# A change to a kernel

A Trainium2 kernel in Tile for eight cores. Each change is traced through the code before it is run; then its result is given, and at the end why.

## The inputs

From the reference program:

~~~python
D_MODEL = 2048
BATCH = 1
SEQ = 512
DEPTH = 2
NORM_EPS = 1e-6
BLOCK = 128
LRU_WIDTH = 1024
LRU_BLOCKS = 8
LRU_BLOCK_DIM = LRU_WIDTH // LRU_BLOCKS
CONV_WIDTH = 4
LRU_C = 8.0
SWA_Q_HEADS = 16
SWA_KV_HEADS = 2
SWA_HEAD_DIM = 64
SWA_GROUP = SWA_Q_HEADS // SWA_KV_HEADS
SWA_WIDTH = SWA_Q_HEADS * SWA_HEAD_DIM
SWA_KV_WIDTH = SWA_KV_HEADS * SWA_HEAD_DIM
WINDOW = 128
EVEN_SPLITS = [LRU_WIDTH, LRU_WIDTH, SWA_WIDTH, SWA_KV_WIDTH, SWA_KV_WIDTH, SWA_WIDTH]
EVEN_IN = sum(EVEN_SPLITS)
EVEN_MIX = LRU_WIDTH + SWA_WIDTH
MLA_HEADS = 8
MLA_Q_RANK = 768
MLA_KV_RANK = 512
MLA_NOPE = 128
MLA_ROPE = 64
MLA_V = 128
MLA_WIDTH = MLA_HEADS * MLA_V
ROPE_THETA = 10000.0
DIFF_HEADS = 8
DIFF_QK = 64
DIFF_V = 2 * DIFF_QK
DIFF_QK_WIDTH = DIFF_HEADS * 2 * DIFF_QK
DIFF_WIDTH = DIFF_HEADS * DIFF_V
DIFF_LAYER_IDX = 1
DIFF_LAMBDA_INIT = 0.8 - 0.6 * math.exp(-0.3 * DIFF_LAYER_IDX)
ODD_IN = sum(ODD_SPLITS)
ODD_MIX = MLA_WIDTH + DIFF_WIDTH
~~~

The reference program's inputs, by name, type and shape, before any split over the cores:

~~~text
x: bfloat16 [1, 512, 2048]
norm_gains: bfloat16 [2, 2048]
final_norm_gain: bfloat16 [2048]
l0_w_in: bfloat16 [2048, 4352]
l0_conv_w: bfloat16 [4, 1024]
l0_conv_b: bfloat16 [1024]
l0_gate_x_w: bfloat16 [8, 128, 128]
l0_gate_x_b: bfloat16 [8, 128]
l0_gate_a_w: bfloat16 [8, 128, 128]
l0_gate_a_b: bfloat16 [8, 128]
l0_lru_lambda: bfloat16 [1024]
l0_sinks: bfloat16 [16]
l0_w_out: bfloat16 [2048, 2048]
l1_w_in: bfloat16 [2048, 6464]
l1_q_norm: bfloat16 [768]
l1_w_uq: bfloat16 [768, 1536]
l1_kv_norm: bfloat16 [512]
l1_w_ukv: bfloat16 [512, 2048]
l1_lambda_q1: bfloat16 [64]
l1_lambda_k1: bfloat16 [64]
l1_lambda_q2: bfloat16 [64]
l1_lambda_k2: bfloat16 [64]
l1_subln: bfloat16 [128]
l1_w_out: bfloat16 [2048, 2048]
~~~

## The kernel

This version passes the check below. Parts that the changes do not touch are left out, as marked.

~~~python
import math
import ml_dtypes
import numpy as np
import concourse.bass as bass
from concourse import mybir
from concourse.replica_groups import get_cc_xor_peer_info
AL = mybir.AluOpType
AF = mybir.ActivationFunctionType
AX = mybir.AxisListType
BF = mybir.dt.bfloat16
F16 = mybir.dt.float16
F32 = mybir.dt.float32
I32 = mybir.dt.int32
ALLC = ("core_a", "core_b", "hbm")
LAMBDA_INIT = 0.8 - 0.6 * math.exp(-0.3)
NEG = -1e9
def input_shard_spec():
    return {
        "final_norm_gain": (ALLC,),
        "l0_conv_w": (None, ALLC),
        "l0_conv_b": (ALLC,),
        "l0_gate_x_w": (ALLC, None, None),
# ... lines 23 to 63 left out
def kernel(tc, ins, outs):
# ... lines 65 to 74 left out
    with tc.sbuf_pool(name="sb", bufs=1) as sb, tc.psum_pool(name="ps", bufs=1) as ps:
        def TB(shape, dt, name):
            return sb.tile(shape, dt, name=name)
        p0c = tc.sbuf_pool(name="p0", bufs=1)
        p0 = p0c.__enter__()
        def T0(shape, dt, name):
            return p0.tile(shape, dt, name=name)
        def PA(name, dt=F32):
            return ps.tile([128, 512], dt, name=name, tag="A", bufs=4)
        def PS(name, dt=F32):
            return ps.tile([128, 512 if dt == F32 else 1024], dt, name=name, tag="S", bufs=2)
        def PT(name, dt=F32):
            return ps.tile([128, 512 if dt == F32 else 1024], dt, name=name, tag="T", bufs=2)
# ... lines 88 to 102 left out
        def ldx(j):
            nc.sync.dma_start(xn[:, :, 256 * j:256 * j + 256], x_d[:, :, 256 * j:256 * j + 256])
# ... lines 105 to 119 left out
        wga = TB([128, 128], BF, "wga")
        nc.gpsimd.dma_start(wgx[:], ins["l0_gate_x_w"][0])
        nc.gpsimd.dma_start(wga[:], ins["l0_gate_a_w"][0])
        rows = TB([1, 1024], BF, "rows")
        nc.gpsimd.dma_start(rows[0:1, 160:162], ins["l0_sinks"][None, :])
        wlg = T0([128, 16, 128], BF, "wlg")
        nc.sync.dma_start(wlg[:], w0[:, :, bass.ds(pid * 128 + 1024, 128)])
        wsg = T0([128, 16, 128], BF, "wsg")
        nc.sync.dma_start(wsg[:], w0[:, :, bass.ds(pid * 128 + 3328, 128)])
        nc.sync.dma_start(rows[0:1, 0:96], ins["l1_q_norm"][None, :])
        nc.sync.dma_start(rows[0:1, 96:160], ins["l1_kv_norm"][None, :])
        nc.sync.dma_start(rows[0:1, 256:512], ins["final_norm_gain"][None, :])
        for i, n in enumerate(("l1_lambda_q1", "l1_lambda_k1", "l1_lambda_q2", "l1_lambda_k2")):
            nc.sync.dma_start(rows[0:1, 512 + 64 * i:576 + 64 * i], ins[n][None, :])
        xo = T0([128, 4, 256], BF, "xo")
        nc.sync.dma_start(xo[:], x_d[:, :, bass.ds(pid * 256, 256)])
        g1r = TB([2, 128], BF, "g1r")
        nc.sync.dma_start(g1r[:], ins["norm_gains"][1].rearrange("(r c) -> r c", c=128)[bass.ds(pid * 2, 2), :])
        wo0 = T0([128, 16, 256], BF, "wo0")
        nc.sync.dma_start(wo0[:], ins["l0_w_out"][:].rearrange("(k p) c -> p k c", p=128))
        wlat = TB([128, 16, 168], BF, "wlat")
        nc.sync.dma_start(wlat[:, :, 0:96], w1[:, :, bass.ds(pid * 96, 96)])
        nc.sync.dma_start(wlat[:, :, 96:160], w1[:, :, bass.ds(pid * 64 + 768, 64)])
        nc.sync.dma_start(wlat[:, :, 160:168], w1[:, :, bass.ds(pid * 8 + 1280, 8)])
        wl1 = {n: sb.tile([128, 16, 128], BF, name="w_" + n) for n in ("dq", "dk", "dv", "mg", "dg")}
        wl1_off = {"dq": 2368, "dk": 3392, "dv": 4416, "mg": 1344, "dg": 5440}
        wuq = TB([128, 6, 256], BF, "wuq")
        wukv = TB([128, 4, 256], BF, "wukv")
        wo1 = TB([128, 16, 256], BF, "wo1")
        sel = TB([96, 258], F16, "sel")
        def gated(dst, src, after):
            if after is not None:
                idx = tuple([slice(0, 1)] + [0] * (len(dst.shape) - 2) + [slice(0, 1)])
                nc.gpsimd.tensor_copy(dst[idx], after)
            nc.sync.dma_start(dst, src)
        def load_w1(n, after):
            gated(wl1[n][:], w1[:, :, bass.ds(pid * 128 + wl1_off[n], 128)], after)
        load_w1("dq", None)
        load_w1("dk", None)
        ya_all = TB([128, 8, 512], F16, "ya_all")
        yb_all = TB([128, 8, 512], F16, "yb_all")
# ... lines 161 to 166 left out
        yd_all = ya_all
        rcv = [hxf[t // 2][:, 2064 * (t % 2):2064 * (t % 2) + 2064].bitcast(F32).rearrange("p (r f) -> p r f", r=8) for t in range(4)]
        for h in hxf:
            nc.gpsimd.memset(h[:, 4096:4128], 0.0)
        identh = TB([128, 128], F16, "identh")
        onesf = TB([128, 128], F32, "onesf")
        onesb = TB([128, 128], BF, "onesb")
        mhalf = TB([128, 4], F32, "mhalf")
        p1_box = []
        def rsq(v, n, name, scale):
            vv = sb.tile([128, n], F32, name=name + "_v")
            nc.vector.tensor_scalar(vv[:], v, scale, 1e-6, op0=AL.mult, op1=AL.add)
            y = sb.tile([128, n], F32, name=name + "_y")
            nc.gpsimd.tensor_tensor(y[:], vv[:], mhalf[:, 0:n], op=AL.pow)
            return y
        def bcast_cols(col, name):
            hl = sb.tile([128, 2, 4], BF, name=name + "_hl")
            nc.gpsimd.tensor_copy(hl[:, 0, :], col)
            nc.gpsimd.tensor_tensor(hl[:, 1, :], col, hl[:, 0, :], op=AL.subtract)
            p = PT(name + "_p")
            for t in range(4):
                for e in range(2):
                    nc.tensor.matmul(p[:, 128 * t:128 * t + 128], lhsT=hl[:, e, t:t + 1].to_broadcast([128, 128]), rhs=identb, start=(e == 0), stop=(e == 1))
            r = (p1_box[0] if p1_box else sb).tile([128, 512], F32, name=name)
            nc.scalar.copy(r[:], p[:])
            return r
        with tc.manual_schedule(engines={mybir.EngineType.PE, mybir.EngineType.Pool}), tc.collective(
            replica_groups=groups,
            shared_outs=[t[:] for t in (ya_all, yb_all, hxf[0], hxf[1], ssq_all, gq, gkv, g3)],
            sems=20,
        ) as cc:
            sems = iter(cc.sems)
            def allgather(dst, src, pattern, **sizes):
                s = next(sems)
                inc = cc.remote_dma_broadcast_einops(dst, src, remote_sem=s, repeat=pattern, sizes=sizes or None)
                cc.wait_inc(s, inc, acquire=[dst])
            queue = []
            def push(cost, fn):
                queue.append((cost, fn))
            def fill(n):
                while queue and (n > 0 or queue[0][0] == 0):
                    c, fn = queue.pop(0)
                    fn()
                    n -= c
            def drain():
                fill(10 ** 6)
            def mm_t(dst, w, kt, rhs, st, sp):
                nc.tensor.matmul(dst[:], lhsT=w[:, kt, :], rhs=rhs, start=st, stop=sp)
            epsc = TB([128, 1], F32, "epsc")
            nc.vector.memset(epsc[:], 1e-6)
            nc.gpsimd.memset(mhalf[:], -0.5)
            nc.vector.memset(onesf[:], 1.0)
# ... lines 219 to 229 left out
            sp4 = TB([128, 2], F32, "sp4")
            nc.scalar.activation(sp4[:, 0:1], lamc[:], AF.Softplus, scale=-1.0)
            nc.scalar.activation(sqj[:, 0:1], sp4[:, 0:1], AF.Sqrt)
            nc.vector.tensor_scalar(sp4[:, 1:2], sp4[:, 0:1], -4.0, None, op0=AL.mult)
            nc.vector.tensor_scalar(sp4[:, 0:1], sp4[:, 0:1], 4.0, None, op0=AL.mult)
# ... lines 235 to 251 left out
            def zx(kt):
                mm_t(pzx, wx, kt, hT[:, kt, :], kt == 0, kt == 15)
# ... lines 254 to 289 left out
            inv0 = TB([128, 4], F32, "inv0")
            nc.scalar.activation(inv0[:], ss0[:], AF.Sqrt, bias=epsc[:, 0:1], scale=1.0 / 2048)
            r0 = TB([128, 4], F32, "r0")
            nc.vector.reciprocal(r0[:], inv0[:])
            pzkv, pzq = PA("pzkv"), PA("pzq")
            for t in range(4):
                for k4 in range(4):
                    def f(t=t, k4=k4):
                        for kt in range(4 * k4, 4 * k4 + 4):
                            nc.tensor.matmul(pzkv[:, 128 * t:128 * t + 128], lhsT=hT[:, kt, 128 * t:128 * t + 128], rhs=wkv[:, kt, :], start=(kt == 0), stop=(kt == 15))
                    push(1, f)
            kk = T0([128, 4, 128], F16, "kk")
            def kv_out():
                zkv = pzkv[:].rearrange("p (t c) -> p t c", t=4)
                r0b = r0[:].unsqueeze(2).to_broadcast([128, 4, 64])
                nc.vector.tensor_tensor(kk[:, :, 0:64], zkv[:, :, 0:64], r0b, op=AL.mult)
                nc.vector.tensor_tensor(vz[:, :, 0, 0:64], zkv[:, :, 64:128], r0b, op=AL.mult)
                nc.gpsimd.tensor_copy(kk[:, :, 64:128], kk[:, :, 0:64])
                nc.gpsimd.tensor_copy(vz[:, :, 1, 64:128], vz[:, :, 0, 0:64])
            push(0, kv_out)
            def k_tr():
                ktp = PT("ktp", F16)
                for t in range(4):
                    nc.tensor.transpose(ktp[:, 128 * t:128 * t + 128], kk[:, t, :], identh[:])
                nc.scalar.copy(kz[0:64, 0, :], ktp[0:64, 0:512])
                nc.vector.tensor_copy(kz[64:128, 1, :], ktp[64:128, 0:512])
            fill(7)
            rb0 = bcast_cols(r0[:], "rb0")
            nc.vector.tensor_tensor(xin[:, 3:515], pzx[:], rb0[:], op=AL.mult)
            nc.scalar.activation(sqj[:, 0:1], rb0[:, 0:1], AF.Tanh)
            qT = T0([128, 512], F16, "qT")
            for kt in range(16):
                push(1, lambda kt=kt: mm_t(pzq, wq, kt, hT[:, kt, :], kt == 0, kt == 15))
                if kt == 5:
                    push(1, k_tr)
            push(0, lambda: nc.vector.scalar_tensor_tensor(qT[:], pzq[:], 0.125, rb0[:], op0=AL.mult, op1=AL.mult))
            fill(7)
            pcv = PT("pcv")
            for i in range(4):
                nc.tensor.matmul(pcv[:], lhsT=cdg[:, i, :], rhs=xin[:, i:i + 512], start=(i == 0), stop=(i == 3))
            xc = T0([128, 512], F16, "xc")
            nc.scalar.activation(xc[:], pcv[:], AF.Identity, bias=prc[:, 20:21])
            fill(5)
            pgi, pgr = PA("pgi"), PA("pgr")
            nc.tensor.matmul(pgr[:], lhsT=wga[:], rhs=xc[:], start=True, stop=True)
            nc.tensor.matmul(pgi[:], lhsT=wgx[:], rhs=xc[:], start=True, stop=True)
            ti = T0([128, 512], F32, "ti")
            tr = T0([128, 512], F32, "tr")
            nc.scalar.activation(tr[:], pgr[:], AF.Tanh, bias=prc[:, 35:36], scale=0.5)
            la = T0([128, 512], F32, "la")
            lt = T0([128, 512], F32, "lt")
            nc.scalar.activation(la[:], tr[:], AF.Exp, bias=sp4[:, 1:2], scale=sp4[:, 1:2])
            nc.scalar.activation(lt[:], tr[:], AF.Tanh, bias=sp4[:, 0:1], scale=sp4[:, 0:1])
            nc.scalar.activation(ti[:], pgi[:], AF.Tanh, bias=prc[:, 34:35], scale=0.5)
            a2 = T0([128, 512], F32, "a2")
            nc.gpsimd.tensor_tensor(a2[:], la[:], la[:], op=AL.mult)
            nc.vector.scalar_tensor_tensor(a2[:], a2[:], 1.0, lt[:], op0=AL.add, op1=AL.mult)
            nc.scalar.activation(a2[:], a2[:], AF.Sqrt, scale=0.25)
            uu = T0([128, 512], F32, "uu")
            nc.vector.scalar_tensor_tensor(uu[:], ti[:], 1.0, xc[:], op0=AL.add, op1=AL.mult)
            nc.vector.tensor_tensor(uu[:], uu[:], a2[:], op=AL.mult)
            hh = T0([128, 512], F32, "hh")
            nc.vector.tensor_tensor_scan(hh[:], la[:], uu[:], 0.0, op0=AL.mult, op1=AL.add)
            drain()
            pzl, pzs = PA("pzl"), PA("pzs")
            gl, tl = T0([128, 512], F32, "gl"), T0([128, 512], F32, "tl")
            ya = T0([128, 512], F16, "ya")
            for kt in range(16):
                push(1, lambda kt=kt: mm_t(pzl, wlg, kt, hT[:, kt, :], kt == 0, kt == 15))
            def ya_out():
                nc.vector.tensor_tensor(gl[:], pzl[:], rb0[:], op=AL.mult)
                nc.scalar.activation(tl[:], gl[:], AF.Tanh, scale=0.5)
                nc.vector.scalar_tensor_tensor(gl[:], tl[:], 1.0, gl[:], op0=AL.add, op1=AL.mult)
                nc.vector.scalar_tensor_tensor(ya[:], hh[:], 0.5, gl[:], op0=AL.mult, op1=AL.mult)
                allgather(ya_all[:], ya[:], "R p f -> S p R f")
            push(0, ya_out)
            for kt in range(16):
                push(1, lambda kt=kt: mm_t(pzs, wsg, kt, hT[:, kt, :], kt == 0, kt == 15))
            gs, ts_ = lt, tr
            def gs_out():
                nc.vector.tensor_tensor(gs[:], pzs[:], rb0[:], op=AL.mult)
                nc.scalar.activation(ts_[:], gs[:], AF.Tanh, scale=0.5)
                nc.vector.scalar_tensor_tensor(gs[:], ts_[:], 1.0, gs[:], op0=AL.add, op1=AL.mult)
            push(0, gs_out)
            pw = T0([128, 4, 2, 256], F16, "pw")
            pwT = T0([128, 4, 4, 128], F16, "pwT")
# ... lines 376 to 395 left out
            def swa_tr(n):
                tpp = PT("tpp", F16)
                lo = 0 if n else 128
                for h in range(2):
                    for b in range(lo // 128, 2):
                        nc.tensor.transpose(tpp[:, 256 * h + 128 * b:256 * h + 128 * b + 128], pw[:, n, h, 128 * b:128 * b + 128], identh[:])
                if n:
                    nc.scalar.copy(pwT[:, n, :, :].rearrange("p a b -> p (a b)"), tpp[:, 0:512])
                else:
                    for h in range(2):
                        nc.vector.tensor_copy(pwT[:, n, 2 * h + 1, :], tpp[:, 256 * h + 128:256 * h + 256])
            def swa_pv(n):
                todo = [(h, b) for h in range(2) for b in range(0 if n else 1, 2)]
                for i, (h, b) in enumerate(todo):
                    nc.tensor.matmul(po[:, 128 * n:128 * n + 128], lhsT=vz[:, n - 1 + b, h, :], rhs=pwT[:, n, 2 * h + b, :], start=(i == 0), stop=(i == len(todo) - 1))
            px = {}
            def px_res(m):
                px[m] = PA("px%d" % m)
                for t in range(4):
                    nc.tensor.matmul(px[m][:, 128 * t:128 * t + 128], lhsT=xo[:, t, 128 * m:128 * m + 128], rhs=identb, start=(t == 0), stop=False)
            def px_a(m, r):
                nc.tensor.matmul(px[m][:], lhsT=wo0[:, r, 128 * m:128 * m + 128], rhs=ya_all[:, r, :], start=False, stop=False)
# ... lines 418 to 467 left out
            for m in range(2):
                for r in range(8):
                    nc.tensor.matmul(px[m][:], lhsT=wo0[:, 8 + r, 128 * m:128 * m + 128], rhs=yb_all[:, r, :], start=False, stop=(r == 7))
                nc.vector.scalar_tensor_tensor(h1[:, m, :], px[m][:], prc[:, 32 + m:33 + m], rb0[:], op0=AL.mult, op1=AL.mult)
                nc.scalar.activation(sq1[:, m, :], px[m][:], AF.Square)
                allgather(hx[m], h1[:, m, :], "R p f -> S p R f")
# ... lines 474 to 478 left out
            allgather(ssq_all[:], sqr[:], "R p f -> S (R p) f")
            load_w1("dg", h1[0:1, 1, 0:1])
            dkz = TB([128, 2, 512], F16, "dkz")
            nc.gpsimd.memset(dkz[:], 0.0)
# ... lines 483 to 486 left out
            def T1(shape, dt, name):
                return p1.tile(shape, dt, name=name)
# ... lines 489 to 493 left out
            def latd(t):
                return plat[t // 2][:, 168 * (t % 2):168 * (t % 2) + 168]
            def nat(m, r, dst, w, n, per):
                for t in range(4):
                    nc.tensor.matmul(dst(t), lhsT=hx[m][:, r, 128 * t:128 * t + 128], rhs=w[:, 2 * r + m, :n],
                                     start=(m == 0 and r == 0 and t % per == 0), stop=(m == 1 and r == 7 and t % per == per - 1))
            def tra(m, r, dst, w):
                mm_t(dst, w, 2 * r + m, hx[m][:, r, :], m == 0 and r == 0, m == 1 and r == 7)
            def lat_m(m):
                for r in range(8):
                    nat(m, r, latd, wlat, 168, 2)
            def dv_m(m, r):
                if m == 0 and r == 0:
                    pdv["p"] = PA("pdv")
                nat(m, r, lambda t: pdv["p"][:, 128 * t:128 * t + 128], wl1["dv"], 128, 4)
            sc_m = 192.0 ** -0.5
            lat_m(0)
            for r in range(8):
                tra(0, r, pdq, wl1["dq"])
            for r in range(8):
                tra(0, r, pdk, wl1["dk"])
            ps1 = PT("ps1")
            for t in range(4):
                nc.tensor.matmul(ps1[:, t:t + 1], lhsT=ssq_all[:, 128 * t:128 * t + 128], rhs=onesf[0:8, 0:1], start=True, stop=True)
            r1 = rsq(ps1[:, 0:4], 4, "nr1", 1.0 / 2048)
            r1s, r1h = T1([128, 4], F32, "r1s"), T1([128, 4], F32, "r1h")
            nc.gpsimd.tensor_tensor(r1s[:], r1[:], inv0[:], op=AL.mult)
            nc.gpsimd.tensor_scalar(r1h[:], r1s[:], 0.5, None, op0=AL.mult)
            lat_m(1)
            for r in range(4):
                tra(1, r, pdq, wl1["dq"])
            rb1 = bcast_cols(r1s[:], "rb1")
            for r in range(4, 8):
                tra(1, r, pdq, wl1["dq"])
            gated(wuq[:, :, 0:192], ins["l1_w_uq"][:].rearrange("(p t) c -> p t c", t=6), r1s[0:1, 1:2])
            gated(wukv[:], ins["l1_w_ukv"][:].rearrange("(p t) c -> p t c", t=4), r1s[0:1, 2:3])
            gated(csq[:], csq_d[:], r1s[0:1, 0:1])
            gated(tk[:], tk_d[:], r1s[0:1, 1:2])
            gated(sel[:], sel_d[:], r1s[0:1, 2:3])
            nc.gpsimd.tensor_copy(wuq[:, :, 192:224], wuq[:, :, 160:192])
            nc.gpsimd.tensor_copy(wuq[:, :, 224:256], wuq[:, :, 128:160])
            lath = T1([128, 4, 172], F16, "lath")
            lss = T1([128, 4, 2], F32, "lss")
            lsj = T1([128, 96], BF, "lsj")
            for t in range(4):
                nc.vector.scalar_tensor_tensor(lath[:, t, 0:160], latd(t)[:, 0:160], r1s[:, t:t + 1], gbc[:, 0:160], op0=AL.mult, op1=AL.mult)
            for t in range(4):
                nc.scalar.activation(lsj[:, 0:96], latd(t)[:, 0:96], AF.Square, scale=r1s[:, t:t + 1], accum_out=lss[:, t, 0:1])
                nc.scalar.activation(lsj[:, 0:64], latd(t)[:, 96:160], AF.Square, scale=r1s[:, t:t + 1], accum_out=lss[:, t, 1:2])
            for i in range(2):
                nc.vector.tensor_tensor(lath[:, 2 * i:2 * i + 2, 160:168], plat[i][:, 0:336].rearrange("p (t c) -> p t c", t=2)[:, :, 160:168],
                                        r1s[:, 2 * i:2 * i + 2].unsqueeze(2).to_broadcast([128, 2, 8]), op=AL.mult)
            lh = lath[:, :, 168:172].rearrange("p t (a b) -> p t a b", b=2)
            nc.vector.tensor_copy(lh[:, :, :, 0], lss[:])
# ... lines 548 to 557 left out
            for r in range(4, 8):
                tra(1, r, pdk, wl1["dk"])
            nc.vector.scalar_tensor_tensor(dqT[:], pdq[:], 0.125, rb1[:], op0=AL.mult, op1=AL.mult)
            for c in range(2):
                hs = slice(64 * c, 64 * c + 64)
                nc.vector.tensor_tensor(dkz[hs, c, :], pdk[hs, :], rb1[hs, :], op=AL.mult)
            dv = T1([128, 4, 128], F16, "dv")
            for m in range(2):
                for r in range(8):
                    push(1, lambda m=m, r=r: dv_m(m, r))
            push(0, lambda: nc.vector.tensor_tensor(dv[:], pdv["p"][:].rearrange("p (t c) -> p t c", t=4), r1s[:].unsqueeze(2).to_broadcast([128, 4, 128]), op=AL.mult))
            def lat_b():
                tplb = PT("tplb", F16)
                for t in range(4):
                    nc.tensor.transpose(tplb[0:76, 128 * t:128 * t + 128], lath[:, t, 96:172], identh[:])
                nc.scalar.copy(sB[:], tplb[0:76, 0:512])
                allgather(gkv[:], sB[0:64, :], "R (i t) s -> S (R i) t s", t=4)
                allgather(g3[:], sB[64:76, :], "R p s -> S (R p) s")
            pdg = PA("pdg")
            for m in range(2):
                for r in range(8):
                    push(1, lambda m=m, r=r: nat(m, r, lambda t: pdg[:, 128 * t:128 * t + 128], wl1["dg"], 128, 4))
            gd, td = T1([128, 4, 128], F32, "gd"), T1([128, 4, 128], F32, "td")
            def gd_out():
                for t in range(4):
                    nc.scalar.activation(td[:, t, :], pdg[:, 128 * t:128 * t + 128], AF.Tanh, scale=r1h[:, t:t + 1])
                nc.vector.scalar_tensor_tensor(gd[:], td[:], 1.0, pdg[:].rearrange("p (t c) -> p t c", t=4), op0=AL.add, op1=AL.mult)
            push(0, gd_out)
            pqn, pqr, pkn, pvm, pmg = {}, {}, {}, {}, {}
            qn, qr, kn, krT = (T1([128, 512], F16, n) for n in ("qn", "qr", "kn", "krT"))
            vm = T1([128, 4, 128], F16, "vm")
            rr = {}
            gm, tm = T1([128, 512], F32, "gm"), T1([128, 512], F32, "tm")
            def stats():
                psl = PT("psl")
                for t in range(4):
                    nc.tensor.matmul(psl[:, 2 * t:2 * t + 2], lhsT=g3[:, 128 * t:128 * t + 128], rhs=sel[:, 256:258], start=True, stop=True)
                lsv = T1([128, 2, 4], F32, "lsv")
                pslv = psl[:, 0:8].rearrange("p (t a) -> p t a", a=2)
                nc.vector.tensor_scalar(lsv[:, 0, :], pslv[:, :, 0], 1.0 / 768, 1e-6, op0=AL.mult, op1=AL.add)
                nc.vector.tensor_scalar(lsv[:, 1, :], pslv[:, :, 1], 1.0 / 512, 1e-6, op0=AL.mult, op1=AL.add)
                rr["rqk"] = T1([128, 8], F32, "rqk")
                nc.gpsimd.tensor_tensor(rr["rqk"][:, 4:8], lsv[:, 1, :], mhalf[:], op=AL.pow)
                nc.gpsimd.tensor_tensor(rr["rqk"][:, 0:4], lsv[:, 0, :], mhalf[:], op=AL.pow)
            def stats_b():
                rr["k"] = bcast_cols(rr["rqk"][:, 4:8], "rbk")
            krc = T1([96, 2, 512], F16, "krc")
            def kr_pre():
                nc.gpsimd.tensor_tensor(krc[:, 0, :], g3[:], tk[:, 0:512], op=AL.mult)
                nc.gpsimd.tensor_tensor(krc[:, 1, :], g3[:], tk[:, 512:1024], op=AL.mult)
            def kr():
                pkr = PT("pkr")
                nc.tensor.matmul(pkr[:], lhsT=sel[:, 0:128], rhs=krc[:, 0, :], start=True, stop=False)
                nc.tensor.matmul(pkr[:], lhsT=sel[:, 128:256], rhs=krc[:, 1, :], start=False, stop=True)
                nc.scalar.copy(krT[:], pkr[:])
            def up(box, name, w, c0, g, t, nt):
                if t == 0:
                    box["p"] = PA(name)
                nc.tensor.matmul(box["p"][:], lhsT=w[:, t, c0:c0 + 128], rhs=g[:, t, :], start=(t == 0), stop=(t == nt - 1))
            for t in range(6):
                push(1, lambda t=t: up(pqn, "pqn", wuq, 0, gq, t, 6))
            push(0, lambda: nc.scalar.mul(qn[:], pqn["p"][:], sc_m))
            for t in range(4):
                push(1, lambda t=t: up(pkn, "pkn", wukv, 0, gkv, t, 4))
            push(1, stats_b)
            push(0, lambda: nc.vector.tensor_tensor(kn[:], pkn["p"][:], rr["k"][:], op=AL.mult))
            for t in range(6):
                push(1, lambda t=t: up(pqr, "pqr", wuq, 128, gq, t, 6))
            push(0, lambda: nc.vector.scalar_tensor_tensor(qr[:], pqr["p"][:], sc_m, csq[:], op0=AL.mult, op1=AL.mult))
            push(1, kr)
            for m in range(2):
                for r in range(8):
                    def f(m=m, r=r):
                        if m == 0 and r == 0:
                            pmg["p"] = PA("pmg")
                        tra(m, r, pmg["p"], wl1["mg"])
                    push(1, f)
            def gm_out():
                nc.vector.tensor_tensor(gm[:], pmg["p"][:], rb1[:], op=AL.mult)
                nc.scalar.activation(tm[:], gm[:], AF.Tanh, scale=0.5)
                nc.vector.scalar_tensor_tensor(gm[:], tm[:], 1.0, gm[:], op0=AL.add, op1=AL.mult)
            push(0, gm_out)
            for s_ in range(4):
                def f(s_=s_):
                    if s_ == 0:
                        pvm["p"] = PA("pvm")
                    for t in range(4):
                        nc.tensor.matmul(pvm["p"][:, 128 * s_:128 * s_ + 128], lhsT=gkv[:, t, 128 * s_:128 * s_ + 128], rhs=wukv[:, t, 128:256], start=(t == 0), stop=(t == 3))
                push(1, f)
            push(0, lambda: nc.vector.tensor_tensor(vm[:], pvm["p"][:].rearrange("p (t c) -> p t c", t=4), rr["rqk"][:, 4:8].unsqueeze(2).to_broadcast([128, 4, 128]), op=AL.mult))
            pod = {}
            pd_ = T1([128, 2, 4, 512], F16, "pd_")
            std = T1([128, 4, 8], F32, "std")
            aT = T1([128, 4, 512], F16, "aT")
            od = T1([128, 4, 128], F32, "od")
            odq = T1([128, 128], F32, "odq")
            def diff_sc(i):
                n = 128 * (i + 1)
                sc2 = []
                for c in range(2):
                    sc = PS("scd")
                    sc2.append(sc)
                    nc.tensor.matmul(sc[:, 0:n], lhsT=dqT[:, 128 * i:128 * i + 128], rhs=dkz[:, c, 0:n], start=True, stop=False)
                    nc.tensor.matmul(sc[:, n - 128:n], lhsT=identb, rhs=cb[:, 256:384], start=False, stop=True)
                    nc.vector.tensor_reduce(std[:, i, c:c + 1], sc[:, 0:n], axis=AX.X, op=AL.max, negate=True)
                    nc.scalar.activation(pd_[:, c, i, 0:n], sc[:, 0:n], AF.Exp, bias=std[:, i, c:c + 1], accum_out=std[:, i, 2 + c:3 + c])
                nc.vector.reciprocal(std[:, i, 4:6], std[:, i, 2:4])
                nc.vector.scalar_tensor_tensor(std[:, i, 6:7], std[:, i, 5:6], nlam[:, 0:1], std[:, i, 2:3], op0=AL.mult, op1=AL.mult)
                nc.vector.scalar_tensor_tensor(pd_[:, 0, i, 0:n], pd_[:, 1, i, 0:n], std[:, i, 6:7], pd_[:, 0, i, 0:n], op0=AL.mult, op1=AL.add)
            def diff_tr(i):
                n = 128 * (i + 1)
                tpd = PT("tpd", F16)
                for b in range(i + 1):
                    nc.tensor.transpose(tpd[:, 128 * b:128 * b + 128], pd_[:, 0, i, 128 * b:128 * b + 128], identh[:])
                nc.scalar.copy(aT[:, i, 0:n], tpd[:, 0:n])
            def diff_pv(i):
                if not pod:
                    pod["p"] = PA("pod")
                for b in range(i + 1):
                    nc.tensor.matmul(pod["p"][:, 128 * i:128 * i + 128], lhsT=aT[:, i, 128 * b:128 * b + 128], rhs=dv[:, b, :], start=(b == 0), stop=(b == i))
                nc.vector.tensor_scalar(od[:, i, :], pod["p"][:, 128 * i:128 * i + 128], std[:, i, 4:5], None, op0=AL.mult)
                nc.scalar.activation(odq[:], od[:, i, :], AF.Square, scale=128.0 ** -0.5, accum_out=std[:, i, 7:8])
                nc.gpsimd.tensor_scalar(std[:, i, 7:8], std[:, i, 7:8], 1e-6, None, op0=AL.add)
                nc.gpsimd.tensor_tensor(rd[:, i:i + 1], std[:, i, 7:8], mhalf[:, 0:1], op=AL.pow)
                nc.gpsimd.tensor_tensor(rd[:, i:i + 1], rd[:, i:i + 1], r1s[:, i:i + 1], op=AL.mult)
            rd = T1([128, 4], F32, "rd")
            ydn = T1([128, 4, 128], F16, "ydn")
            yd = [T1([128, 128], F16, "yd%d" % t) for t in range(4)]
            yd_t = yd_all[:].rearrange("p r f -> p (r f)").rearrange("p (t r f) -> p t r f", t=4, r=8)
            def ydn_out(i):
                nc.vector.scalar_tensor_tensor(ydn[:, i, :], od[:, i, :], rd[:, i:i + 1], gd[:, i, :], op0=AL.mult, op1=AL.mult)
            def yd_out(i):
                tpy = PT("tpy", F16)
                nc.tensor.transpose(tpy[:, 0:128], ydn[:, i, :], identh[:])
                nc.scalar.activation(yd[i][:], tpy[:, 0:128], AF.Copy, scale=subl[:, 0:1])
                allgather(yd_t[:, i], yd[i][:], "R p f -> S p R f")
            pm = T1([128, 4, 512], F16, "pm")
            pmT = T1([128, 4, 512], F16, "pmT")
            stm = T1([128, 4, 4], F32, "stm")
            yc = [T1([128, 128], F16, "yc%d" % t) for t in range(4)]
            yc_t = yb_all[:].rearrange("p r f -> p (r f)").rearrange("p (t r f) -> p t r f", t=4, r=8)
            pf = {}
            def mla_sc(i):
                n = 128 * (i + 1)
                q0 = slice(128 * i, 128 * i + 128)
                sc = PS("scm")
                nc.tensor.matmul(sc[:, 0:n], lhsT=qn[:, q0], rhs=kn[:, 0:n], start=True, stop=False)
                nc.tensor.matmul(sc[:, 0:n], lhsT=qr[:, q0], rhs=krT[:, 0:n], start=False, stop=False)
                nc.tensor.matmul(sc[:, n - 128:n], lhsT=identb, rhs=cb[:, 256:384], start=False, stop=True)
                nc.vector.tensor_reduce(stm[:, i, 0:1], sc[:, 0:n], axis=AX.X, op=AL.max, negate=True)
                nc.vector.tensor_tensor(stm[:, i, 0:1], stm[:, i, 0:1], rr["rqk"][:, i:i + 1], op=AL.mult)
                nc.scalar.activation(pm[:, i, 0:n], sc[:, 0:n], AF.Exp, bias=stm[:, i, 0:1], scale=rr["rqk"][:, i:i + 1], accum_out=stm[:, i, 1:2])
                nc.vector.reciprocal(stm[:, i, 1:2], stm[:, i, 1:2])
                nc.vector.tensor_scalar(pm[:, i, 0:n], pm[:, i, 0:n], stm[:, i, 1:2], None, op0=AL.mult)
            def mla_tr(i):
                n = 128 * (i + 1)
                tpm = PT("tpm", F16)
                for b in range(i + 1):
                    nc.tensor.transpose(tpm[:, 128 * b:128 * b + 128], pm[:, i, 128 * b:128 * b + 128], identh[:])
                nc.scalar.copy(pmT[:, i, 0:n], tpm[:, 0:n])
            def mla_pv(i):
                q0 = slice(128 * i, 128 * i + 128)
                poc = PT("poc")
                for b in range(i + 1):
                    nc.tensor.matmul(poc[:, 0:128], lhsT=vm[:, b, :], rhs=pmT[:, i, 128 * b:128 * b + 128], start=(b == 0), stop=(b == i))
                nc.vector.scalar_tensor_tensor(yc[i][:], poc[:, 0:128], 0.5, gm[:, q0], op0=AL.mult, op1=AL.mult)
                allgather(yc_t[:, i], yc[i][:], "R p f -> S p R f")
            def pf_d(t, r4):
                tt = slice(128 * t, 128 * t + 128)
                if r4 == 0:
                    pf[t] = PA("pf%d" % t)
                    for m in range(2):
                        nc.tensor.matmul(pf[t][:, 128 * m:128 * m + 128], lhsT=x1b[:, m, tt], rhs=identb, start=(m == 0), stop=False)
                for r in range(4 * r4, 4 * r4 + 4):
                    nc.tensor.matmul(pf[t][:, 0:256], lhsT=yd_t[:, t, r, :], rhs=wo1[:, 8 + r, :], start=False, stop=False)
            out_d = out[0].rearrange("(t p) d -> t p d", p=128)
            snd = [rcv[t][:, 0, :] for t in range(4)]
            def gather_to_rank0(t):
                s = next(sems)
                for arm in tc.SwitchCoreId([mybir.EngineType.Pool], n=128):
                    rank = arm.logical % 8
                    if rank:
                        peer = get_cc_xor_peer_info(arm.logical, rank)
                        cc.remote_dma(rcv[t][:, rank, :], snd[t], remote_sem=s, pid=peer.peer_pid,
                                      routing_id=peer.peer_routing_id, dma_engine_mask=peer.peer_dma_mask)
                    else:
                        total = 0
                        for r in range(1, 8):
                            total += get_cc_xor_peer_info(arm.logical + r, r).peer_dma_mask.bit_count()
                        cc.wait_inc(s, total, acquire=[rcv[t]])
            fsq = T1([128, 256], F32, "fsq")
            fst = T1([128, 4], F32, "fst")
            def fin(t):
                for r in range(8):
                    nc.tensor.matmul(pf[t][:, 0:256], lhsT=yc_t[:, t, r, :], rhs=wo1[:, r, :], start=False, stop=(r == 7))
                nc.vector.tensor_tensor(snd[t][:, 0:128].bitcast(BF), pf[t][:, 0:256], gbc[:, 256:512], op=AL.mult)
                nc.scalar.activation(fsq[:], pf[t][:, 0:256], AF.Square, accum_out=snd[t][:, 128:129])
                gather_to_rank0(t)
            def fin_b(t):
                nc.vector.tensor_reduce(fst[:, t:t + 1], rcv[t][:, :, 128], axis=AX.X, op=AL.add)
                rf = T1([128, 1], F32, "rf%d" % t)
                nc.scalar.activation(rf[:], fst[:, t:t + 1], AF.Sqrt, bias=epsc[:, 0:1], scale=1.0 / 2048)
                nc.vector.reciprocal(rf[:], rf[:])
                ob = p1.tile([128, 8, 256], BF, name="ob%d" % t)
                nc.vector.tensor_scalar(ob[:], rcv[t][:, :, 0:128].bitcast(BF), rf[:, 0:1], None, op0=AL.mult)
                nc.sync.dma_start(out_d[t], ob[:].rearrange("p r c -> p (r c)"))
            fill(3)
            lat_b()
            fill(2)
            diff_sc(3)
            fill(6)
            diff_sc(2)
            load_w1("mg", pd_[0:1, 0, 2, 0:1])
            gated(wo1[:], ins["l1_w_out"][:].rearrange("(k p) c -> p k c", p=128), pd_[0:1, 1, 2, 0:1])
            fill(6)
            diff_tr(3)
            stats()
            kr_pre()
            fill(5)
            diff_pv(3)
            diff_sc(1)
            fill(5)
            diff_tr(2)
            fill(5)
            diff_pv(2)
            diff_sc(0)
            fill(4)
            diff_tr(1)
            fill(4)
            ydn_out(3)
            diff_pv(1)
            diff_tr(0)
            fill(2)
            yd_out(3)
            fill(2)
            ydn_out(2)
            diff_pv(0)
            fill(4)
            yd_out(2)
            ydn_out(1)
            fill(4)
            ydn_out(0)
            mla_sc(3)
            mla_sc(2)
            fill(4)
            yd_out(1)
            fill(4)
            yd_out(0)
            fill(4)
            mla_tr(3)
            mla_sc(1)
            fill(4)
            mla_tr(2)
            mla_sc(0)
            drain()
            nc.scalar.activation(fsq[:, 0:1], stm[:, 0, 1:2], AF.Sqrt)
            pf_d(3, 0)
            pf_d(3, 1)
            mla_tr(1)
            mla_pv(3)
            pf_d(2, 0)
            mla_pv(2)
            mla_tr(0)
            mla_pv(1)
            pf_d(2, 1)
            mla_pv(0)
            pf_d(1, 0)
            pf_d(1, 1)
            with tc.manual_schedule(engines={mybir.EngineType.PE, mybir.EngineType.Pool, mybir.EngineType.DVE, mybir.EngineType.Activation}):
                fin(3)
                fin(2)
                pf_d(0, 0)
                pf_d(0, 1)
                fin(1)
                fin_b(3)
                fin(0)
                fin_b(2)
                fin_b(1)
                fin_b(0)
            p1c.__exit__(None, None, None)
~~~

## The check

Each version is built for the chip and then run in the instruction-level simulator with its race detector on. The run must end, and the outputs must be finite and agree with the reference within bounds. A version can fail by a data race, a semaphore race, a deadlock, NaN or inf, wrong values, a read of memory that it has not written, or a refusal by the build. The simulator fills memory that was never written with NaN and refuses most reads of bytes that still belong to an earlier tile. Tile gives a tile its slot at its first write; tiles of one tag take their slots in the order in which the code first writes them, while other ready work may be reordered; a deadlock over slots is found when the kernel is built.

## Change 1, to the kernel above

~~~diff
--- before.py
+++ after.py
@@ -179,10 +179,12 @@
             y = sb.tile([128, n], F32, name=name + "_y")
             nc.gpsimd.tensor_tensor(y[:], vv[:], mhalf[:, 0:n], op=AL.pow)
             return y
-        def bcast_cols(col, name):
+        def split_cols(col, name):
             hl = sb.tile([128, 2, 4], BF, name=name + "_hl")
             nc.gpsimd.tensor_copy(hl[:, 0, :], col)
             nc.gpsimd.tensor_tensor(hl[:, 1, :], col, hl[:, 0, :], op=AL.subtract)
+            return hl
+        def bcast_cols(hl, name):
             p = PT(name + "_p")
             for t in range(4):
                 for e in range(2):
@@ -314,7 +316,7 @@
                 nc.scalar.copy(kz[0:64, 0, :], ktp[0:64, 0:512])
                 nc.vector.tensor_copy(kz[64:128, 1, :], ktp[64:128, 0:512])
             fill(7)
-            rb0 = bcast_cols(r0[:], "rb0")
+            rb0 = bcast_cols(split_cols(r0[:], "rb0"), "rb0")
             nc.vector.tensor_tensor(xin[:, 3:515], pzx[:], rb0[:], op=AL.mult)
             nc.scalar.activation(sqj[:, 0:1], rb0[:, 0:1], AF.Tanh)
             qT = T0([128, 512], F16, "qT")
@@ -518,11 +520,12 @@
             r1 = rsq(ps1[:, 0:4], 4, "nr1", 1.0 / 2048)
             r1s, r1h = T1([128, 4], F32, "r1s"), T1([128, 4], F32, "r1h")
             nc.gpsimd.tensor_tensor(r1s[:], r1[:], inv0[:], op=AL.mult)
+            hl1 = split_cols(r1s[:], "rb1")
             nc.gpsimd.tensor_scalar(r1h[:], r1s[:], 0.5, None, op0=AL.mult)
             lat_m(1)
             for r in range(4):
                 tra(1, r, pdq, wl1["dq"])
-            rb1 = bcast_cols(r1s[:], "rb1")
+            rb1 = bcast_cols(hl1, "rb1")
             for r in range(4, 8):
                 tra(1, r, pdq, wl1["dq"])
             gated(wuq[:, :, 0:192], ins["l1_w_uq"][:].rearrange("(p t) c -> p t c", t=6), r1s[0:1, 1:2])
@@ -598,9 +601,10 @@
                 nc.vector.tensor_scalar(lsv[:, 1, :], pslv[:, :, 1], 1.0 / 512, 1e-6, op0=AL.mult, op1=AL.add)
                 rr["rqk"] = T1([128, 8], F32, "rqk")
                 nc.gpsimd.tensor_tensor(rr["rqk"][:, 4:8], lsv[:, 1, :], mhalf[:], op=AL.pow)
+                rr["hlk"] = split_cols(rr["rqk"][:, 4:8], "rbk")
                 nc.gpsimd.tensor_tensor(rr["rqk"][:, 0:4], lsv[:, 0, :], mhalf[:], op=AL.pow)
             def stats_b():
-                rr["k"] = bcast_cols(rr["rqk"][:, 4:8], "rbk")
+                rr["k"] = bcast_cols(rr["hlk"], "rbk")
             krc = T1([96, 2, 512], F16, "krc")
             def kr_pre():
                 nc.gpsimd.tensor_tensor(krc[:, 0, :], g3[:], tk[:, 0:512], op=AL.mult)
@@ -632,11 +636,12 @@
                             pmg["p"] = PA("pmg")
                         tra(m, r, pmg["p"], wl1["mg"])
                     push(1, f)
-            def gm_out():
+            def gm_a():
                 nc.vector.tensor_tensor(gm[:], pmg["p"][:], rb1[:], op=AL.mult)
                 nc.scalar.activation(tm[:], gm[:], AF.Tanh, scale=0.5)
+            def gm_b():
                 nc.vector.scalar_tensor_tensor(gm[:], tm[:], 1.0, gm[:], op0=AL.add, op1=AL.mult)
-            push(0, gm_out)
+            push(0, gm_a)
             for s_ in range(4):
                 def f(s_=s_):
                     if s_ == 0:
@@ -661,6 +666,8 @@
                     nc.tensor.matmul(sc[:, n - 128:n], lhsT=identb, rhs=cb[:, 256:384], start=False, stop=True)
                     nc.vector.tensor_reduce(std[:, i, c:c + 1], sc[:, 0:n], axis=AX.X, op=AL.max, negate=True)
                     nc.scalar.activation(pd_[:, c, i, 0:n], sc[:, 0:n], AF.Exp, bias=std[:, i, c:c + 1], accum_out=std[:, i, 2 + c:3 + c])
+            def diff_mx(i):
+                n = 128 * (i + 1)
                 nc.vector.reciprocal(std[:, i, 4:6], std[:, i, 2:4])
                 nc.vector.scalar_tensor_tensor(std[:, i, 6:7], std[:, i, 5:6], nlam[:, 0:1], std[:, i, 2:3], op0=AL.mult, op1=AL.mult)
                 nc.vector.scalar_tensor_tensor(pd_[:, 0, i, 0:n], pd_[:, 1, i, 0:n], std[:, i, 6:7], pd_[:, 0, i, 0:n], op0=AL.mult, op1=AL.add)
@@ -707,6 +714,8 @@
                 nc.vector.tensor_reduce(stm[:, i, 0:1], sc[:, 0:n], axis=AX.X, op=AL.max, negate=True)
                 nc.vector.tensor_tensor(stm[:, i, 0:1], stm[:, i, 0:1], rr["rqk"][:, i:i + 1], op=AL.mult)
                 nc.scalar.activation(pm[:, i, 0:n], sc[:, 0:n], AF.Exp, bias=stm[:, i, 0:1], scale=rr["rqk"][:, i:i + 1], accum_out=stm[:, i, 1:2])
+            def mla_mx(i):
+                n = 128 * (i + 1)
                 nc.vector.reciprocal(stm[:, i, 1:2], stm[:, i, 1:2])
                 nc.vector.tensor_scalar(pm[:, i, 0:n], pm[:, i, 0:n], stm[:, i, 1:2], None, op0=AL.mult)
             def mla_tr(i):
@@ -753,77 +762,86 @@
                 nc.vector.tensor_tensor(snd[t][:, 0:128].bitcast(BF), pf[t][:, 0:256], gbc[:, 256:512], op=AL.mult)
                 nc.scalar.activation(fsq[:], pf[t][:, 0:256], AF.Square, accum_out=snd[t][:, 128:129])
                 gather_to_rank0(t)
+            rf = [T1([128, 1], F32, "rf%d" % t) for t in range(4)]
             def fin_b(t):
                 nc.vector.tensor_reduce(fst[:, t:t + 1], rcv[t][:, :, 128], axis=AX.X, op=AL.add)
-                rf = T1([128, 1], F32, "rf%d" % t)
-                nc.scalar.activation(rf[:], fst[:, t:t + 1], AF.Sqrt, bias=epsc[:, 0:1], scale=1.0 / 2048)
-                nc.vector.reciprocal(rf[:], rf[:])
+                nc.scalar.activation(rf[t][:], fst[:, t:t + 1], AF.Sqrt, bias=epsc[:, 0:1], scale=1.0 / 2048)
+            def fin_c(t):
+                nc.vector.reciprocal(rf[t][:], rf[t][:])
                 ob = p1.tile([128, 8, 256], BF, name="ob%d" % t)
-                nc.vector.tensor_scalar(ob[:], rcv[t][:, :, 0:128].bitcast(BF), rf[:, 0:1], None, op0=AL.mult)
+                nc.vector.tensor_scalar(ob[:], rcv[t][:, :, 0:128].bitcast(BF), rf[t][:, 0:1], None, op0=AL.mult)
                 nc.sync.dma_start(out_d[t], ob[:].rearrange("p r c -> p (r c)"))
-            fill(3)
-            lat_b()
-            fill(2)
-            diff_sc(3)
-            fill(6)
-            diff_sc(2)
-            load_w1("mg", pd_[0:1, 0, 2, 0:1])
-            gated(wo1[:], ins["l1_w_out"][:].rearrange("(k p) c -> p k c", p=128), pd_[0:1, 1, 2, 0:1])
-            fill(6)
-            diff_tr(3)
-            stats()
-            kr_pre()
-            fill(5)
-            diff_pv(3)
-            diff_sc(1)
-            fill(5)
-            diff_tr(2)
-            fill(5)
-            diff_pv(2)
-            diff_sc(0)
-            fill(4)
-            diff_tr(1)
-            fill(4)
-            ydn_out(3)
-            diff_pv(1)
-            diff_tr(0)
-            fill(2)
-            yd_out(3)
-            fill(2)
-            ydn_out(2)
-            diff_pv(0)
-            fill(4)
-            yd_out(2)
-            ydn_out(1)
-            fill(4)
-            ydn_out(0)
-            mla_sc(3)
-            mla_sc(2)
-            fill(4)
-            yd_out(1)
-            fill(4)
-            yd_out(0)
-            fill(4)
-            mla_tr(3)
-            mla_sc(1)
-            fill(4)
-            mla_tr(2)
-            mla_sc(0)
-            drain()
-            nc.scalar.activation(fsq[:, 0:1], stm[:, 0, 1:2], AF.Sqrt)
-            pf_d(3, 0)
-            pf_d(3, 1)
-            mla_tr(1)
-            mla_pv(3)
-            pf_d(2, 0)
-            mla_pv(2)
-            mla_tr(0)
-            mla_pv(1)
-            pf_d(2, 1)
-            mla_pv(0)
-            pf_d(1, 0)
-            pf_d(1, 1)
             with tc.manual_schedule(engines={mybir.EngineType.PE, mybir.EngineType.Pool, mybir.EngineType.DVE, mybir.EngineType.Activation}):
+                fill(3)
+                lat_b()
+                fill(2)
+                diff_sc(3)
+                fill(6)
+                diff_sc(2)
+                diff_mx(3)
+                load_w1("mg", pd_[0:1, 0, 3, 0:1])
+                gated(wo1[:], ins["l1_w_out"][:].rearrange("(k p) c -> p k c", p=128), pd_[0:1, 0, 3, 0:1])
+                fill(6)
+                diff_tr(3)
+                stats()
+                kr_pre()
+                diff_mx(2)
+                fill(4)
+                diff_pv(3)
+                diff_sc(1)
+                fill(4)
+                diff_tr(2)
+                diff_mx(1)
+                fill(4)
+                diff_pv(2)
+                diff_sc(0)
+                fill(4)
+                diff_tr(1)
+                diff_mx(0)
+                fill(4)
+                diff_pv(1)
+                ydn_out(3)
+                diff_tr(0)
+                fill(3)
+                yd_out(3)
+                ydn_out(2)
+                diff_pv(0)
+                fill(4)
+                yd_out(2)
+                fill(7)
+                ydn_out(1)
+                mla_sc(3)
+                mla_sc(2)
+                ydn_out(0)
+                fill(4)
+                yd_out(1)
+                mla_mx(3)
+                fill(4)
+                yd_out(0)
+                mla_mx(2)
+                fill(3)
+                mla_tr(3)
+                mla_sc(1)
+                fill(4)
+                mla_tr(2)
+                mla_sc(0)
+                mla_mx(1)
+                drain()
+                gm_b()
+                mla_mx(0)
+                nc.scalar.activation(fsq[:, 0:1], stm[:, 0, 1:2], AF.Sqrt)
+                pf_d(3, 0)
+                mla_tr(1)
+                pf_d(3, 1)
+                mla_pv(3)
+                mla_tr(0)
+                mla_pv(2)
+                pf_d(2, 0)
+                mla_pv(1)
+                mla_pv(0)
+                pf_d(2, 1)
+                pf_d(1, 0)
+                pf_d(1, 1)
                 fin(3)
                 fin(2)
                 pf_d(0, 0)
@@ -831,7 +849,11 @@
                 fin(1)
                 fin_b(3)
                 fin(0)
+                fin_c(3)
                 fin_b(2)
+                fin_c(2)
                 fin_b(1)
+                fin_c(1)
                 fin_b(0)
+                fin_c(0)
             p1c.__exit__(None, None, None)
~~~

### Trace

1. Hunks in order.
 - `bcast_cols` is split. `split_cols` writes the BF16 tile `name + "_hl"` on Pool, and `bcast_cols(hl, name)` keeps the eight matmuls, the T-tag tile and the ACT copy.
 - `rb0`: same calls, nested.
 - `rb1`: `hl1` is now made right after `r1s`, before `r1h` and `lat_m(1)`.
 - `rqk`: `rr["hlk"]` is made in `stats`, between the two pows, and `stats_b` uses it.
 - `gm_out` becomes `gm_a` (queued) and `gm_b` (direct call).
 - `diff_sc` loses its last three DVE lines to `diff_mx`; `mla_sc` loses its last two to `mla_mx`.
 - `fin_b` is split into `fin_b` and `fin_c`; `rf` becomes a list of four tiles.
 - The final schedule moves inside the inner `manual_schedule`, with DVE and Activation added. The order and fill counts change, and both gates read `pd_[0:1, 0, 3, 0:1]`.
 - The tail interleaves `fin_c`.

2. `split_cols`. Are the names, pools and sizes the same? `sb.tile([128, 2, 4], BF, name=name + "_hl")` keeps the names `rb0_hl`, `rb1_hl` and `rbk_hl`, each made once. `hl1` is read by `rb1 = bcast_cols(hl1, "rb1")` after `r1s` and the split were written. `split_cols(rr["rqk"][:, 4:8], "rbk")` follows the pow that writes columns 4:8. That is a Pool instruction reading what Pool just wrote, on the same partitions, and Tile tracks the dependency as well. All operands are in SBUF, so Pool is legal. Closed.

3. The queue, numbered by cost.
 - dv matmuls 1–16, then the `dv` write.
 - `pdg` 17–32, then `gd_out`.
 - `pqn` 33–38, then `qn`.
 - `pkn` 39–42, `stats_b` 43, then `kn`.
 - `pqr` 44–49, then `qr`.
 - `kr` 50.
 - `pmg` 51–66, then `gm_a`.
 - `pvm` 67–70, then `vm`.

 `fill(n)` also runs zero-cost items at the head once n is spent, by `(n > 0 or queue[0][0] == 0)`. Items left over from the omitted lines 548–557 cannot be counted. Any of those would sit at the head.

4. Running counts in the new schedule:
 - 3, `lat_b`; 5, `diff_sc(3)`; 11, `diff_sc(2)`, `diff_mx(3)`, the gates.
 - 17, `diff_tr(3)`, `stats`, `kr_pre`, `diff_mx(2)`.
 - 21, `diff_pv(3)`, `diff_sc(1)`; 25, `diff_tr(2)`, `diff_mx(1)`; 29, `diff_pv(2)`, `diff_sc(0)`.
 - 33, `diff_tr(1)`, `diff_mx(0)`; 37, `diff_pv(1)`, `ydn_out(3)`, `diff_tr(0)`.
 - 40, `yd_out(3)`, `ydn_out(2)`, `diff_pv(0)`; 44, `yd_out(2)`.
 - 51, `ydn_out(1)`, `mla_sc(3)`, `mla_sc(2)`, `ydn_out(0)`.
 - 55, 59, 62, then `mla_tr(3)`, `mla_sc(1)`; 66, then `drain` to 70.

5. Does any reader come before its writer in this order?
 - `diff_pv(3)` reads `dv`: written at 16, read after 21.
 - `ydn_out(3)` reads `gd`: `gd_out` runs inside the fill that reaches 33, and the read is after 37.
 - `stats_b` at 43 reads `rr["hlk"]`, set in `stats` after 17.
 - `mla_sc(3)` needs `qn` (38), `kn` (43), `qr` (49) and `krT` (50). The count stands at 51, so the margin is one item. Leftover queue items could break this, but the old order gave 3, 5, 11, 17, 22, 27, 32, 36, 40, 42, 44, 48 before `ydn_out(0); mla_sc(3)`.

6. Correction to the last figures. The old list has one more `fill(4)`: 44 comes after `ydn_out(3)` and `yd_out(3)`, then `fill(4)` gives 48 and the next gives 52. The old count at `mla_sc(3)` is therefore 52, and the new one is 51. The printed queue puts `kr` at 50, so the reader still follows. With exactly two leftover cost items the new order would fail; the printed lines push none after the earlier `drain()` except in omitted parts, and the verdict does not rest on those.

7. Split softmax pieces. Does each scaling precede its transpose? `diff_mx(3)` is before `diff_tr(3)`, `diff_mx(2)` before `diff_tr(2)`, and `diff_mx(1)` and `diff_mx(0)` likewise. `diff_pv(i)` reads `std[:, i, 4:5]`, which `diff_mx(i)` wrote earlier each time. `mla_mx(3)` and `mla_mx(2)` come before `mla_tr(3)` and `mla_tr(2)`. `mla_mx(1)` and `mla_mx(0)` come before `mla_tr(1)` and `mla_tr(0)`. Each of the eight calls occurs once.

8. `gm_b`. It adds 1 to `tm` and multiplies `gm`, after `drain()` ran `gm_a` at 66. The first reader, `mla_pv(3)`, comes after `gm_b()`. `vm` is written in the drain as well, so nothing reads a half-made gate.

9. Gates. `pd_[0:1, 0, 3, 0:1]` is first written by `diff_sc(3)` and rescaled by `diff_mx(3)`, both above the gates. Pool then waits for DVE, whose chain needs only work already emitted. The `mg` matmuls start at 51 and `wo1` is first read in `pf_d(3, 0)`, both after the loads. Closed by `nc.sync.dma_start(dst, src)` inside `gated`.

10. Strict order on four engines: can a slot cycle arise? In tag S, each `scd` or `scm` tile is written, reduced and exponentiated within its call. `diff_sc(2)` reuses slots whose last reader, the Exp of `diff_sc(3)`, is already emitted, and `diff_mx(3)` touches no PSUM. In tag T, `tplb`, `tpd`, `psl`, `tpy`, `rbk_p`, `pkr`, `tpm` and `poc` are all read to the end within their own function. At most one is open in emission order, against two slots.

11. Tag A, four slots. The earlier occupants `plat`, `pdq` and `pdk` have their printed readers before the block. `pdv` closes at 16 and `pdg` lives 17–32. `pod` lives from the point after 21 to `diff_pv(0)` after 40. `pqn` starts at 33, `pkn` at 39, `pqr` at 44, `pmg` at 51, `pvm` at 67. If slots rotate, `pdv`, `pdg`, `pod`, `pqn` take 0–3, and `pkn`, `pqr`, `pmg`, `pvm` follow on 0–3. `pmg` meets `pod`'s slot after `pod`'s last read. `pf3`, `pf2`, `pf1` and `pf0` then take slots whose readers (`kn`, `qr`, `gm_a`, `vm`) are all emitted. Every wait points backwards in one common order, so no cycle forms.

12. Cross-core order. Outside the arms of `gather_to_rank0` all cores run the same Pool sequence, and each `allgather` sends before its own `wait_inc`. The printed `sems` uses keep their number; only the interleaving changes, identically on every core.

13. Could a remote `rcv` write hit `hxf` while rank 0 still reads `hx`? `fin(3)` needs `yc` from every core. Rank 0's `mla_pv(3)` depends on `gm_b`, hence on all sixteen `pmg` matmuls, the last `hx` readers. TensorE matmuls complete in program order, as the Trainium skill's TensorE page states, so the earlier `hx` reads are finished too. No overlap.

14. Tail. `fin_b(t)` writes `rf[t]` on ACT; `fin_c(t)` takes its reciprocal on DVE, then scales and stores. Every `fin_c(t)` follows its `fin_b(t)`, and `fin(0)`, which writes `hxf[0]`, comes between without touching `rcv[3]` in `hxf[1]`. The dummy Sqrt reads `stm[:, 0, 1:2]` after `mla_mx(0)`. The four `rf` tiles have distinct names as before, so space does not grow.

15. Weighing. No step leaves a fault. The riskiest new access is `mla_sc(3)` reading `krT` with the queue at 51, closed by `push(1, kr)` being item 50. The next is the strict DVE/ACT order, closed by every tile's readers being emitted before its slot is asked for again. The remaining doubt lies in the omitted queue lines and in the longer inner manual block. The forecast is a pass.

Verdict before the run: it passes the check (chance of passing: 85 in 100).

### Result

The version passed the check.

## Why change 1 passed

A near version read memory that it had not written, or went out of bounds:

~~~text
concourse.bass_interp.WorkerFailure: Worker process crashed during simulation: 1 (exit code 1), 2 (exit code 1), 3 (exit code 1), 4 (exit code 1), 5 (exit code 1), 6 (exit code 1), 7 (exit code 1), 8 (exit code 1)
Worker 1 raised RuntimeError: Attempt to read data for sbuf tensor qr_917 (id: 106) accessed memory that's potentially conflicting with
- wx_113 (line 81, id: 10)
(The other workers' errors are in this exception's `raised`, and on stderr.)
~~~

From that version to this one:

~~~diff
--- before.py
+++ after.py
@@ -809,5 +809,5 @@
                 fill(4)
                 yd_out(2)
-                fill(4)
+                fill(7)
                 ydn_out(1)
                 mla_sc(3)
~~~

It holds by program order. Tile derives dependencies from the order in which the code emits accesses, so `mla_sc(3)` must be emitted after the queue has written `qn`, `kn`, `qr` and `krT`. In the printed queue `kn` follows cost item 43, `qr` follows 49, and `push(1, kr)` is item 50. The fills up to `yd_out(2)` sum to 44, and `fill(7)` takes the queue to 51, one item past `kr`.

The near version differs only in `fill(4)` at that place. Its count at `mla_sc(3)` is 48, so the items 49 and 50 are still queued. The matmul with `lhsT=qr[:, q0]` then comes before any write of `qr`. The message names `qr` and bytes that belong to `wx`, which was likely a tile of the closed `p0` pool whose space `qr` reuses; the declaration of `wx` is left out. `krT` was equally unwritten there. The rule is the check's own: the simulator refuses most reads of bytes that still belong to an earlier tile.

On a chip. No chip run of this version is shown, and a pass in the simulator leaves that open.

The trace in hindsight. The forecast was right. Steps 4 and 5 decided it: 51 against item 50, with `qr` at 49. Step 5 is false where it ends the old fills with "44, 48 before `ydn_out(0); mla_sc(3)`"; the old fills sum to 52, as step 6 corrects. Step 6 is false in "the printed lines push none after the earlier `drain()`": the printed code pushes 32 cost items for `pzl` and `pzs`, plus `ya_out` and `gs_out`, after it. Step 8 is false in "after `drain()` ran `gm_a` at 66": by its own count and the rule of step 3, the `fill(4)` that reaches 66 also runs the zero-cost `gm_a`, before `mla_tr(2)`; `gm_b()` still follows it. Steps 3 and 6 rest on left-out lines for leftover items. The pass at 51 settles that at most one cost item could have been left.

To carry over. When a schedule driven by a counted work queue is reordered, sum the fills up to each direct call and compare with the item number that writes each tile the call reads, zero-cost items included.
